# A change to a kernel

A Trainium2 kernel in Tile. Each change is traced through the code before it is run; then its result is given, and at the end why.

## The inputs

From the reference program:

~~~python
D_MODEL = 1024
BATCH = 1
SEQ = 256
DEPTH = 1
CHUNK = 64
SB_BLOCK = 128
SB_HEADS = 8
SB_HEAD_DIM = 64
SB_WIDTH = SB_HEADS * SB_HEAD_DIM
RET_HEADS = 8
RET_QK_DIM = 64
RET_V_DIM = 128
RET_QK_WIDTH = RET_HEADS * RET_QK_DIM
RET_V_WIDTH = RET_HEADS * RET_V_DIM
IN_COLS = 3 * SB_WIDTH + 2 * RET_QK_WIDTH + 2 * RET_V_WIDTH
N_BRANCHES = 2
ROPE_BASE = 10000.0
N_GROUPS = 4
EXPERTS_PER_GROUP = 4
N_EXPERTS = N_GROUPS * EXPERTS_PER_GROUP
TOP_K_IN_GROUP = 2
D_FF_EXPERT = 512
EPS = 1e-6
kernel_name = "hybrid_stickbreak_retention_hmoe"
_drawn_inputs = setup_inputs
def setup_inputs(seed: int = 0) -> dict:
    key = jax.random.key(seed)
    ks = jax.random.split(key, 20)
    f32 = jnp.float32
    def w(k, shape, fan_in):
        return jax.random.normal(k, shape, f32) * (fan_in ** -0.5)
    def gain(k, shape):
        return 1.0 + 0.02 * jax.random.normal(k, shape, f32)
    L = DEPTH
    return {
        "x": jax.random.normal(ks[0], (BATCH, SEQ, D_MODEL), f32),
        "norm_mix_g": gain(ks[1], (L, D_MODEL)),
        "w_in": w(ks[2], (L, D_MODEL, IN_COLS), D_MODEL),
        "w_gate": w(ks[3], (L, D_MODEL, N_BRANCHES * D_MODEL), D_MODEL),
        "b_gate": 0.02 * jax.random.normal(ks[4], (L, N_BRANCHES * D_MODEL), f32),
        "w_sb_out": w(ks[5], (L, SB_WIDTH, D_MODEL), SB_WIDTH),
        "w_ret_out": w(ks[6], (L, RET_V_WIDTH, D_MODEL), RET_V_WIDTH),
        "ret_norm_g": gain(ks[7], (L, RET_V_WIDTH)),
        "w_out": w(ks[8], (L, D_MODEL, D_MODEL), D_MODEL),
        "norm_ffn_g": gain(ks[9], (L, D_MODEL)),
        "w_group_router": w(ks[10], (L, D_MODEL, N_GROUPS), D_MODEL),
        "b_group_router": 0.01 * jax.random.normal(ks[11], (L, N_GROUPS), f32),
        "w_expert_router": w(ks[12], (L, D_MODEL, N_EXPERTS), D_MODEL),
        "b_expert_router": 0.01 * jax.random.normal(ks[13], (L, N_EXPERTS), f32),
        "w_exp_gate": w(ks[14], (L, N_EXPERTS, D_MODEL, D_FF_EXPERT), D_MODEL),
        "w_exp_up": w(ks[15], (L, N_EXPERTS, D_MODEL, D_FF_EXPERT), D_MODEL),
        "w_exp_down": w(ks[16], (L, N_EXPERTS, D_FF_EXPERT, D_MODEL), D_FF_EXPERT),
        "norm_final_g": gain(ks[17], (D_MODEL,)),
    }
def setup_inputs(seed=0):
    import zlib
    import numpy as np
    out = dict(_drawn_inputs(seed))
    spreads = {}
    factors = {'b_gate': 4.699,
     'ret_norm_g': 22.508,
     'b_group_router': 32.787,
     'b_expert_router': 28.134,
     'norm_final_g': 8.255,
     'norm_ffn_g': 7.38}
    for name, (base, spread) in spreads.items():
        noise = np.random.default_rng([zlib.crc32(name.encode()), seed]).standard_normal(out[name].shape)
        drawn = base * np.exp(spread * noise) if base else spread * noise
        out[name] = __import__('jax').numpy.asarray(drawn.astype(out[name].dtype))
    for name, factor in factors.items():
        out[name] = (out[name] * factor).astype(out[name].dtype)
    return out
~~~

## The kernel

This version passes the check below.

~~~python
from contextlib import ExitStack
import numpy as np
import concourse.bass as bass
import concourse.tile as tile
from concourse import mybir
from concourse._compat import with_exitstack
F32 = mybir.dt.float32
F32R = mybir.dt.float32r
BF16 = mybir.dt.bfloat16
I32 = mybir.dt.int32
AF = mybir.ActivationFunctionType
ALU = mybir.AluOpType
AX = mybir.AxisListType
P = 128
T = 256
D = 1024
KC = D // P
NB = T // P
NE = 16
CAP = 64
PLACE = 1024
EPS = 1e-6
SLOTS = 27
LIMIT = [
    (0, 19), (1, 22), (7, 23), (17, 24), (19, 25), (21, 26), (25, 27), (27, 28), (29, 29), (30, 32),
    (39, 33), (43, 34), (45, 40), (47, 41), (49, 42), (51, 43), (52, 46), (53, 47), (55, 48), (56, 49),
    (59, 50), (61, 51), (63, 52),
]
C_NU = 0
C_NO = 128
C_TRI = 256
C_COS = 384
C_SIN = 448
C_LT = 576
C_N = 592
def constants():
    c = np.zeros((P, C_N), np.float32)
    i = np.arange(P)
    c[:, C_NU:C_NU + P] = -(i[:, None] >= i[None, :]).astype(np.float32)
    c[:, C_NO:C_NO + P] = -1.0
    c[:, C_TRI:C_TRI + P] = (i[:, None] < i[None, :]) + PLACE * (i[:, None] == i[None, :])
    half = 32
    inv = np.float32(10000.0) ** (-np.arange(half, dtype=np.float32) / np.float32(half))
    ang = np.arange(T, dtype=np.float32)[:, None] * inv.astype(np.float32)[None, :]
    cos = np.cos(ang.astype(np.float64)).astype(np.float32).reshape(NB, P, half)
    sin = np.sin(ang.astype(np.float64)).astype(np.float32).reshape(NB, P, half)
    c[:, C_COS:C_COS + 64] = cos.transpose(1, 0, 2).reshape(P, 64)
    s2 = np.stack([-sin, sin], axis=2)
    c[:, C_SIN:C_SIN + 128] = s2.transpose(1, 0, 2, 3).reshape(P, 128)
    a = np.arange(4)
    c[:, C_LT:C_LT + 16] = np.where(a[None, :] < a[:, None], 0.0, np.finfo(np.float32).tiny).reshape(1, 16)
    lg = np.log(1.0 - 2.0 ** (-5.0 - np.arange(8.0)))
    s = np.arange(P)[:, None]
    t = np.arange(T)[None, :]
    keep = (s // 64) <= (t // 64)
    dist = np.where(keep, np.abs(t - s), 0)
    dec = np.where(keep[None], np.exp(lg[:, None, None] * dist[None]), 0.0) / 8.0
    dec = dec.transpose(1, 0, 2).reshape(P, 8 * T).astype(np.float32)
    return c, np.ascontiguousarray(dec)
R_MG = 0
R_BG = 8
R_RG = 24
R_FG = 32
R_BR = 40
R_WR = 60
R_GN = 220
R_FP = 228
R_N = 236
def pack(ins):
    w = np.concatenate([ins["w_group_router"][0], ins["w_expert_router"][0]], axis=1)
    b = np.concatenate([ins["b_group_router"][0], ins["b_expert_router"][0]])
    return np.ascontiguousarray(np.concatenate([
        ins["norm_mix_g"][0].reshape(KC, P).T,
        ins["b_gate"][0].reshape(16, P).T,
        ins["ret_norm_g"][0].reshape(8, P).T,
        ins["norm_ffn_g"][0].reshape(8, P).T,
        np.broadcast_to(b[None, :], (P, 20)),
        w.reshape(KC, P, 20).transpose(1, 0, 2).reshape(P, 160),
        ins["norm_final_g"].reshape(8, P).T,
        ins["norm_ffn_g"][0].reshape(4, P, 2).transpose(1, 0, 2).reshape(P, 8),
    ], axis=1))
@with_exitstack
def layer(ctx: ExitStack, tc, cst, dec, prm, x, w_in, w_gate, w_sb_out, w_ret_out,
          w_out, w_exp_gate, w_exp_up, w_exp_down, out):
    nc = tc.nc
    pe, act, dve, pool, sp = nc.tensor, nc.scalar, nc.vector, nc.gpsimd, nc.sync
    tt, stt = dve.tensor_tensor, dve.scalar_tensor_tensor
    PSUM = bass.MemoryType.PSUM
    big = ctx.enter_context(tc.tile_pool(name="big", bufs=1))
    sm = ctx.enter_context(tc.tile_pool(name="sm", bufs=1))
    pp = {"d": ctx.enter_context(tc.tile_pool(name="ps_d", bufs=4, space=PSUM)),
          "m": ctx.enter_context(tc.tile_pool(name="ps_m", bufs=2, space=PSUM))}
    pairs = ExitStack()
    pairs.__enter__()
    ps_z = pairs.enter_context(tc.tile_pool(name="ps_z", bufs=1, space=PSUM))
    ctx.enter_context(tc.manual_schedule())
    free = list(range(SLOTS))
    held = {}
    uid = [0]
    def take(shape=(P, 2048), dt=F32):
        s = free.pop(0)
        uid[0] += 1
        t = big.tile(list(shape), dt, name=f"b{uid[0]}", tag=f"s{s}")
        held[id(t)] = (s, t)
        return t
    def give(*ts):
        for t in ts:
            free.append(held.pop(id(t))[0])
    def small(shape, dt=F32, name=None, bufs=1, tag=None):
        uid[0] += 1
        return sm.tile(list(shape), dt, name=f"{name}_{uid[0]}", tag=tag or name, bufs=bufs)
    def bank(name="d", dt=F32):
        uid[0] += 1
        return pp[name].tile([P, 512 if dt == F32 else 1024], dt, name=f"p{uid[0]}", tag=name)
    def bank2():
        uid[0] += 1
        return ps_z.tile([P, 2, 512], F32, name=f"z{uid[0]}", tag="z")
    loads = []
    raws = {}
    limit, loaded = [0], [0]
    def cols(w, c0, n):
        return w[:, c0:c0 + n].rearrange("(kc p) n -> p kc n", p=P)
    def rows(w, r0, nk, c0, n):
        return w[r0:r0 + nk * P, c0:c0 + n].rearrange("(kc p) n -> p kc n", p=P)
    def plan(key, shape, parts, hook=None):
        loads.append((key, shape, parts, hook))
    def pump():
        while loads and loaded[0] < limit[0] and free:
            key, shape, parts, hook = loads.pop(0)
            t = raws[key] = take(shape)
            loaded[0] += 1
            for i, (at, src) in enumerate(parts):
                sp.dma_start(t[at], src)
                if hook:
                    hook(i)
    def along_k(src, pieces):
        n = src.shape[1] // pieces
        cuts = [slice(i * n, (i + 1) * n) for i in range(pieces)]
        return [((slice(None), c), src[:, c]) for c in cuts]
    def drop(key):
        give(raws.pop(key))
    par = small([P, R_N], F32, "par")
    act.dma_start(par, prm)
    xt = take([P, NB, D])
    cw = take([P, 2048])
    con = cw[:, 0:C_N]
    chunks = [(q, tb) for q in range(2) for tb in range(NB)]
    def load_x(i):
        q, tb = chunks[i]
        sp.dma_start(xt[:, tb, 512 * q:512 * q + 512], x[0, tb * P:(tb + 1) * P, 512 * q:512 * q + 512])
    load_x(0)
    load_x(1)
    ones = small([P, P], BF16, "ones")
    dve.memset(ones, 1.0)
    identr = small([P, P], F32R, "identr")
    ident = cw[:, 2048 - P:2048]
    pool.memset(ident, 1.0)
    pool.affine_select(ident, ident, pattern=[[1, P]], compare_op=ALU.is_equal, fill=0.0, base=0,
                       channel_multiplier=-1)
    dve.tensor_copy(identr, ident)
    ident = identr.bitcast(F32)
    mhalf = small([P, 4], F32, "mhalf")
    pool.memset(mhalf, -0.5)
    def keep_warm(n, name="m"):
        ps = bank(name)
        for _ in range(4 * n):
            pe.matmul(ps[:, 0:P], ones, ones, start=True, stop=True)
    units = []
    def dense_a(tag, w, c0, ncol, rhs, evac, nk=KC):
        width = 2048 // nk
        for r in range(ncol // width):
            key = (tag, r)
            plan(key, [P, nk, width], along_k(cols(w, c0 + r * width, width), 1))
            uw = width // 2
            for j in range(2):
                units.append(dict(key=key, sl=(slice(None), slice(j * uw, (j + 1) * uw)), last=j == 1,
                                  shape=(nk, uw), kind="a", x=rhs, evac=evac,
                                  chunk=(r * width + j * uw) // P))
    def dense_b(tag, w, c0, widths, lhs, evac, pieces=1, hook=None):
        at = 0
        for width in widths:
            nk = 2048 // width
            for r in range(KC // nk):
                key = (tag, at, r)
                plan(key, [P, nk, width], along_k(rows(w, r * nk * P, nk, c0 + at, width), pieces), hook)
                uk = nk // 2
                for j in range(2):
                    units.append(dict(key=key, sl=(slice(uk * j, uk * j + uk), slice(None)), last=j == 1,
                                      shape=(uk, width), kind="b", x=lhs, evac=evac,
                                      cols=slice(at, at + width), k0=r * nk + j * uk))
                pieces, hook = 1, None
            at += width
    xh = take([P, KC, T], F32R)
    xl = take([P, KC, T], F32R)
    X = (xh, xl)
    splits = [take([P, 2, 1024], F32R) for _ in range(3)]
    scr = cw[:, C_N + 704:C_N + 1216]
    split_done = [0]
    views = {}
    def split_parts(i):
        u = units[i]
        raw = raws[u["key"]][:, u["sl"][0], u["sl"][1]]
        hi, lo = [splits[i % 3][:, h, :].rearrange("p (a b) -> p a b", a=u["shape"][0]) for h in range(2)]
        views[i] = (hi, lo)
        act.activation(hi, raw, AF.Copy)
        yield
        tt(lo, raw, hi.bitcast(F32), op=ALU.subtract)
        if u["last"]:
            drop(u["key"])
        split_done[0] += 1
        pump()
        yield
    def split_to(n):
        while split_done[0] <= min(n, len(units) - 1):
            list(split_parts(split_done[0]))
    acc = [None]
    deferred = []
    def kth(x, k):
        return x[k // 4][:, k % 4, :] if isinstance(x, list) else x[:, k, :]
    def mm_unit(i):
        u = units[i]
        wh, wl = views.pop(i)
        h, l = u["x"]()
        nk, width = u["shape"]
        outs = []
        if u["kind"] == "a":
            for c in range(width // P):
                ps = bank()[:, 0:T]
                cs = slice(c * P, (c + 1) * P)
                for k in range(nk):
                    pe.matmul(ps, wh[:, k, cs], h[:, k, :], start=k == 0, stop=False)
                    pe.matmul(ps, wh[:, k, cs], l[:, k, :], start=False, stop=False)
                for k in range(nk):
                    pe.matmul(ps, wl[:, k, cs], h[:, k, :], start=False, stop=k == nk - 1)
                outs.append((u["chunk"] + c, ps))
        else:
            if u["k0"] == 0:
                acc[0] = [bank()[:, 0:width] for _ in range(NB)]
            ps = acc[0]
            for n, (a, b) in enumerate(((h, wh), (l, wh), (h, wl))):
                for j in range(nk):
                    k = u["k0"] + j
                    for tb in range(NB):
                        pe.matmul(ps[tb], kth(a, k)[:, tb * P:(tb + 1) * P], b[:, j, :],
                                  start=n == 0 and k == 0, stop=n == 2 and k == KC - 1)
            if u["k0"] + nk == KC:
                outs.append((u["cols"], ps))
        split_to(i + LA)
        run = deferred[:]
        deferred.clear()
        for f in run:
            f()
        for where, ps in outs:
            u["evac"](where, ps)
    A = {}
    def act_tile(name, shape, dt=F32):
        if name not in A:
            A[name] = take(shape, dt)
        return A[name]
    def rstd_of(ss, n, name):
        r = small(ss.shape, F32, name, bufs=2)
        pool.tensor_scalar(r, ss, 1.0 / n, EPS, op0=ALU.mult, op1=ALU.add)
        r2 = small(ss.shape, F32, name + "p", bufs=2)
        pool.tensor_tensor(r2, r, mhalf[:, 0:ss.shape[-1]], op=ALU.pow)
        return r2
    rx = [None]
    rb = cw[:, C_N + 192:C_N + 192 + 2 * T].rearrange("p (a t) -> p a t", a=2)
    csr = cw[:, C_N:C_N + 192].rearrange("p (b k f) -> p b k f", b=NB, k=3)
    def ev_qk(which):
        def f(c, ps):
            t = act_tile("sbqk", [P, 2, 4, T])
            tt(t[:, which, c, :], ps, rb[:, 1 - which, :], op=ALU.mult)
        return f
    def ev_tok(name, n, func=AF.Copy):
        def f(cs, ps):
            t = act_tile(name, [P, NB, n])
            for tb in range(NB):
                act.activation(t[:, tb, cs], ps[tb], func, scale=rx[0][:, tb:tb + 1])
        return f
    def ev_rot(which):
        def f(cs, ps):
            t = act_tile("rot", [P, 2, NB, 512])
            for tb in range(NB):
                s4 = ps[tb].rearrange("p (h b f) -> p h b f", h=8, b=2)
                d4 = t[:, which, tb, :].rearrange("p (h b f) -> p h b f", h=8, b=2)
                u = scr
                u4 = u.rearrange("p (h b f) -> p h b f", h=8, b=2)
                tt(d4, s4, csr[:, tb, 0:1, None, :].rearrange("p a b f -> p a b f").to_broadcast([P, 8, 2, 32]),
                   op=ALU.mult)
                for b in range(2):
                    tt(u4[:, :, b, :], s4[:, :, 1 - b, :], csr[:, tb, 1 + b:2 + b, :].to_broadcast([P, 8, 32]),
                       op=ALU.mult)
                tt(t[:, which, tb, :], t[:, which, tb, :], u, op=ALU.add)
        return f
    def gate(which, c):
        return act_tile(f"g{c // 4}", [P, 2, 4, T])[:, which, c % 4, :]
    def ev_gate(c, ps):
        g = gate(c // 8, c % 8)
        tt(g, ps, rb[:, 0, :], op=ALU.mult)
        deferred.append(lambda: act.activation(g, g, AF.Sigmoid, bias=par[:, R_BG + c:R_BG + c + 1]))
    w0 = w_in[0]
    dense_b("sbv", w0, 1024, [512], lambda: X, ev_tok("sbv", 512), pieces=2,
            hook=lambda i: [load_x(2), load_x(3)] if i == 0 else None)
    dense_a("sbk", w0, 512, 512, lambda: X, ev_qk(1))
    dense_a("sbq", w0, 0, 512, lambda: X, ev_qk(0))
    dense_b("rq", w0, 1536, [512], lambda: X, ev_rot(0))
    dense_b("rk", w0, 2048, [512], lambda: X, ev_rot(1))
    dense_b("rv", w0, 2560, [512, 512], lambda: X, ev_tok("rvt", D))
    plan("dct", [P, 8, T], [(slice(None), dec.rearrange("p (h t) -> p h t", h=8))])
    dense_b("rg", w0, 3584, [512, 512], lambda: X, ev_tok("rgt", D, AF.Silu))
    u_gate = len(units)
    dense_a("gt", w_gate[0], 0, 2048, lambda: X, ev_gate)
    n_in = len(units)
    comb = []
    def combined():
        return [[t[:, h] for t in comb] for h in range(2)]
    def ev_sb(c, ps):
        g = gate(0, c)
        tt(g, ps, g, op=ALU.mult)
    def ev_ret(c, ps):
        g, g0 = gate(1, c), gate(0, c)
        tt(g, ps, g, op=ALU.mult)
        tt(g, g, g0, op=ALU.add)
        def rest():
            if c % 4 == 0:
                comb.append(take([P, 2, 4, T], F32R))
            hi, lo = [comb[c // 4][:, h, c % 4, :] for h in range(2)]
            act.activation(hi, g, AF.Copy)
            tt(lo, g, hi.bitcast(F32), op=ALU.subtract)
            if c % 4 == 3:
                give(A[f"g{c // 4}"])
        if c == 7:
            rest()
        else:
            deferred.append(rest)
    ssh = small([P, 4, NB], F32, "ssh")
    hn, hT = [], []
    wo_cols = []
    def ev_out(cs, ps):
        for tb in range(NB):
            tt(xt[:, tb, cs], ps[tb], xt[:, tb, cs], op=ALU.add)
        wo_cols.extend(slice(c, c + 256) for c in range(cs.start, cs.stop, 256))
    def kcs(n):
        return range(wo_cols[n].start // P, wo_cols[n].stop // P)
    def transpose_h(n, tbs=range(NB)):
        if len(hT) == n:
            hT.append({})
        for tb in tbs:
            b = bank("m")
            for a, k in enumerate(kcs(n)):
                pe.transpose(b[:, a * P:(a + 1) * P], xt[:, tb, k * P:(k + 1) * P], ident)
            hT[n][tb] = small([P, 2, P], F32, "hT", 2, "pt")
            act.activation(hT[n][tb], b[:, 0:T].rearrange("p (k t) -> p k t", k=2), AF.Copy)
    def squares(n, eng, tbs=range(NB)):
        cs = wo_cols[n]
        for tb in tbs:
            j, v, a = bank("d")[:, 0:cs.stop - cs.start], xt[:, tb, cs], ssh[:, n, tb:tb + 1]
            if eng is act:
                act.activation(j, v, AF.Square, accum_out=a)
            else:
                stt(j, v, 1.0, v, op0=ALU.mult, op1=ALU.mult, accum_out=a)
    def row_part(h, n, tb):
        hi, v = hn[0][:, tb, wo_cols[n]], xt[:, tb, wo_cols[n]]
        if h == 0:
            act.activation(hi, v, AF.Copy)
        else:
            tt(hn[1][:, tb, wo_cols[n]], v, hi.bitcast(F32), op=ALU.subtract)
    def logits(lp, n, tbs=range(NB)):
        for a, k in enumerate(kcs(n)):
            for tb in tbs:
                pe.matmul(lp[:, tb, 0:20], hT[n][tb][:, a, :], wr[:, k, :], start=k == 0,
                          stop=k == KC - 1, skip_group_check=True)
    dense_a("so", w_sb_out[0], 0, 1024, lambda: (A["ysbT"][:, 0], A["ysbT"][:, 1]), ev_sb, nk=4)
    dense_a("ro", w_ret_out[0], 0, 1024, lambda: (A["yrh"], A["yrl"]), ev_ret)
    n1 = len(units)
    n_so = n1 - 8
    dense_b("wo", w_out[0], 0, [512, 256, 256], combined, ev_out)
    NP = NE // 2
    def plan_rows(which, w, i):
        for r in range(4):
            e = [w[0, 2 * i + j][256 * r:256 * r + 256].rearrange("(p k) n -> p k n", k=2) for j in range(2)]
            plan((which, i, r), [P, 2, 2, 512], [((slice(None), j), e[j]) for j in range(2)])
    def plan_down(i):
        for r in range(4):
            e = rows(w_exp_down[0, 2 * i + r // 2], 256 * (r % 2), 2, 0, D)
            cut = (i, r) == (NP - 1, 3)
            plan(("d", i, r), [P, 2, D],
                 [((slice(None), k), e[:, k]) for k in range(2)] if cut else [(slice(None), e)])
    STEPS = [("g", 0), ("u", 0)]
    for i in range(NP - 1):
        if i == 3:
            STEPS += [("d", i), ("g", i + 1), ("u", i + 1)]
        elif i == NP - 2:
            STEPS += [("g", i + 1), ("u", i + 1), ("d", i)]
        else:
            STEPS += [("g", i + 1), ("d", i), ("u", i + 1)]
    STEPS.append(("d", NP - 1))
    n_before = len(loads)
    for which, i in STEPS:
        if which == "d":
            plan_down(i)
        else:
            plan_rows(which, w_exp_gate if which == "g" else w_exp_up, i)
    expert_loads = loads[n_before:]
    key, shape, parts, hook = loads[2]
    loads[2] = (key, shape, parts, lambda i: sp.dma_start(con, cst))
    keep_warm(4)
    limit[0] = LIMIT[0][1]
    pump()
    LA = 3
    xg = take([P, 4, 512])
    def x_turn(i):
        q, tb = chunks[i]
        ps = bank("m")
        for k in range(4):
            c = 4 * q + k
            pe.transpose(ps[:, k * P:(k + 1) * P], xt[:, tb, c * P:(c + 1) * P], ident)
        tt(xg[:, i, :].rearrange("p (k t) -> p k t", k=4), ps.rearrange("p (k t) -> p k t", k=4),
           par[:, R_MG + 4 * q:R_MG + 4 * q + 4][:, :, None].to_broadcast([P, 4, P]), op=ALU.mult)
    def x_part(h, i):
        q, tb = chunks[i]
        return X[h][:, 4 * q:4 * q + 4, tb * P:(tb + 1) * P]
    def x_hi(i):
        act.activation(x_part(0, i), xg[:, i, :].rearrange("p (k t) -> p k t", k=4), AF.Copy)
    def x_lo(i, eng):
        eng.tensor_tensor(x_part(1, i), xg[:, i, :].rearrange("p (k t) -> p k t", k=4), x_part(0, i).bitcast(F32),
                          op=ALU.subtract)
    x_turn(0)
    x_hi(0)
    x_turn(1)
    keep_warm(3)
    x_hi(1)
    x_lo(0, dve)
    x_lo(1, pool)
    first = split_parts(0)
    next(first)
    x_turn(2)
    x_hi(2)
    next(first)
    x_turn(3)
    x_hi(3)
    x_lo(2, pool)
    x_lo(3, pool)
    split_to(1)
    give(xg)
    sq = take([P, NB, D])
    ssx = small([P, NB], F32, "ssx")
    for tb in range(NB):
        stt(sq[:, tb, :], xt[:, tb, :], 1.0, xt[:, tb, :], op0=ALU.mult, op1=ALU.mult, accum_out=ssx[:, tb:tb + 1])
    split_to(LA - 1)
    give(sq)
    rx[0] = rstd_of(ssx, D, "rx")
    tri = small([P, P], BF16, "tri")
    idb = small([P, P], BF16, "idb")
    wr = par[:, R_WR:R_WR + 160].rearrange("p (k e) -> p k e", k=KC)
    lt = small([P, 16], F32, "lt")
    iota = small([P, CAP], F32, "iota")
    def norm_tables():
        ps = bank("m")
        for tb in range(NB):
            pe.transpose(ps[:, tb * P:(tb + 1) * P], rx[0][:, tb:tb + 1].to_broadcast([P, P]), ident)
        act.activation(rb[:, 0, :], ps[:, 0:T], AF.Copy)
        act.activation(rb[:, 1, :], ps[:, 0:T], AF.Copy, scale=0.125)
    def rotary_tables():
        for tb in range(NB):
            r = rx[0][:, tb:tb + 1]
            dve.tensor_scalar(csr[:, tb, 0, :], con[:, C_COS + 32 * tb:C_COS + 32 * tb + 32], r, None, op0=ALU.mult)
            dve.tensor_scalar(csr[:, tb, 1:3, :].rearrange("p a f -> p (a f)"),
                              con[:, C_SIN + 64 * tb:C_SIN + 64 * tb + 64], r, None, op0=ALU.mult)
    def late_consts():
        pool.iota(iota, pattern=[[1, CAP]], base=PLACE, channel_multiplier=0, allow_small_or_imprecise_dtypes=True)
        dve.tensor_copy(tri, con[:, C_TRI:C_TRI + P])
        dve.tensor_copy(lt, con[:, C_LT:C_LT + 16])
        dve.tensor_copy(idb, ident)
        tt(wr, wr, par[:, R_FG:R_FG + 8][:, :, None].to_broadcast([P, KC, 20]), op=ALU.mult)
    def hilo(hi, lo, src):
        act.activation(hi, src, AF.Copy)
        stt(lo, src, 1.0, hi.bitcast(F32), op0=ALU.mult, op1=ALU.subtract)
    def causal(t):
        v = bass.AP(tensor=t.tensor, offset=t.offset, ap=[t.ap[0], [512, 2], [256, 2], [1, P]])
        pool.affine_select(v, v, pattern=[[0, 2], [0, 2], [1, P]], compare_op=ALU.is_ge, fill=0.0,
                           base=-1, channel_multiplier=-1)
    def scores(z, kT, qT, p, chain):
        for sb in range(2):
            for j in range(2):
                r = slice(64 * j, 64 * j + 64)
                o = z[:, j, 0:T] if sb == 0 else z[:, j, T:T + P]
                pe.matmul(o, kT[r, p, sb * P:(sb + 1) * P], qT[r, p, sb * P:T],
                          start=sb == 0 or not chain, stop=not chain, skip_group_check=True)
    def sb_steps():
        tmp = take([P, 2, 2, 512])
        parts = take([P, 2048], F32R)
        nu = parts[:, 1536:1536 + P]
        dve.tensor_copy(nu, con[:, C_NU:C_NU + P])
        s_hi, s_lo = [parts[:, 768 * k:768 * k + 768].rearrange("p (j n) -> p j n", j=2) for k in range(2)]
        sbqk, sbv = A.pop("sbqk"), A.pop("sbv")
        ysbT = act_tile("ysbT", [P, 2, 4, T], F32R)
        Z = {}
        def s1(p):
            z = Z[p] = bank2()
            scores(z, sbqk[:, 1], sbqk[:, 0], p, True)
            e, zz = tmp[:, p % 2, :, 0:384], z[:, :, 0:384]
            act.activation(e, zz, AF.Abs)
            act.activation(e, e, AF.Exp, scale=-1.0)
            act.activation(e, e, AF.Ln, bias=1.0)
            stt(e, zz, 0.0, e, op0=ALU.max, op1=ALU.add)
            causal(tmp[:, p % 2])
        def s1b(p):
            hilo(s_hi, s_lo, tmp[:, p % 2, :, 0:384])
            act.activation(small([P, 1], F32, "early"), mhalf[:, 0:1], AF.Exp)
        def s2(p):
            z, t = Z[p], tmp[:, p % 2]
            for j in range(2):
                for part in (s_hi, s_lo):
                    pe.matmul(z[:, j, 0:384], nu, part[:, j], start=False, stop=False, skip_group_check=True)
                pe.matmul(z[:, j, P:T], con[:, C_NO:C_NO + P], t[:, j, T:384], start=False, stop=True,
                          skip_group_check=True)
            act.activation(t[:, :, 0:384], z[:, :, 0:384], AF.Exp)
            causal(t)
        def s3(p):
            t = tmp[:, p % 2]
            y = bank("m")
            for sb in range(2):
                for j in range(2):
                    h = 2 * p + j
                    pe.matmul(y[64 * j:64 * j + 64, sb * P:T], sbv[:, sb, 64 * h:64 * h + 64],
                              t[:, j, 0:T] if sb == 0 else t[:, j, T:384],
                              start=sb == 0, stop=sb == 1, skip_group_check=True)
            hilo(ysbT[:, 0, p, :], ysbT[:, 1, p, :], y[:, 0:T])
        s1(0)
        yield
        for p in range(4):
            s1b(p)
            yield
            yield
            s2(p)
            yield
            if p < 3:
                s1(p + 1)
            s3(p)
            yield
        give(tmp, parts, sbqk, sbv)
    def ret_steps():
        rot = A.pop("rot")
        rqkT = take([P, 2, 4, T])
        dct = raws.pop("dct")
        for which in range(2):
            for q in range(2):
                ps = bank("m").rearrange("p (c t) -> p c t", c=2)
                for c in range(2):
                    hp = 2 * q + c
                    for tb in range(NB):
                        pe.transpose(ps[:, c, tb * P:(tb + 1) * P], rot[:, which, tb, hp * P:(hp + 1) * P], ident)
                act.activation(rqkT[:, which, 2 * q:2 * q + 2, :], ps, AF.Copy)
                if q == 0:
                    yield
            if which == 0:
                yield
        give(rot)
        rvt, rgt = A.pop("rvt"), A.pop("rgt")
        sig = take([P, NB, D])
        yield
        ws = [sig.rearrange("p b (c n) -> p b c n", c=2)[:, b] for b in range(2)]
        yr = (act_tile("yrh", [P, KC, T], F32R), act_tile("yrl", [P, KC, T], F32R))
        Y = {}
        def r1(p):
            z = bank2()
            scores(z, rqkT[:, 1], rqkT[:, 0], p, False)
            w = ws[p % 2]
            tt(w[:, :, 0:T], z[:, :, 0:T], dct[:, 2 * p:2 * p + 2, :], op=ALU.mult)
            tt(w[:, :, T:384], z[:, :, T:384], dct[:, 2 * p:2 * p + 2, 0:P], op=ALU.mult)
        def r2(p):
            w = ws[p % 2]
            y = bank("d")
            for tb in range(NB):
                for j in range(2):
                    h = 2 * p + j
                    o = y[:, (tb * 2 + j) * P:(tb * 2 + j + 1) * P]
                    hs = slice(h * P, (h + 1) * P)
                    pe.matmul(o, w[:, j, tb * P:(tb + 1) * P], rvt[:, 0, hs], start=True, stop=tb == 0)
                    if tb:
                        pe.matmul(o, w[:, j, T:384], rvt[:, 1, hs], start=False, stop=True)
            act.activation(scr, y, AF.Square)
            ssr = small([P, 4], F32, "ssr", 2)
            dve.tensor_reduce(ssr, scr.rearrange("p (g e) -> p g e", g=4), axis=AX.X, op=ALU.add)
            Y[p] = (y, rstd_of(ssr, 128, "rr"))
        def r2b(p):
            y, rr = Y.pop(p)
            for tb in range(NB):
                for j in range(2):
                    hs = slice((2 * p + j) * P, (2 * p + j + 1) * P)
                    g = tb * 2 + j
                    stt(rgt[:, tb, hs], y[:, g * P:(g + 1) * P], rr[:, g:g + 1], rgt[:, tb, hs],
                        op0=ALU.mult, op1=ALU.mult)
        def r3(p):
            ps = bank("m").rearrange("p (c t) -> p c t", c=2)
            for j in range(2):
                h = 2 * p + j
                for tb in range(NB):
                    pe.transpose(ps[:, j, tb * P:(tb + 1) * P], rgt[:, tb, h * P:(h + 1) * P], ident)
            for j in range(2):
                h = 2 * p + j
                g = par[:, R_RG + h:R_RG + h + 1]
                act.activation(yr[0][:, h, :], ps[:, j, :], AF.Copy, scale=g)
            for j in range(2):
                h = 2 * p + j
                g = par[:, R_RG + h:R_RG + h + 1]
                stt(yr[1][:, h, :], ps[:, j, :], g, yr[0][:, h, :].bitcast(F32), op0=ALU.mult, op1=ALU.subtract)
        for n in range(9):
            if 3 <= n < 7:
                r2b(n - 3)
            if 2 <= n < 6:
                r2(n - 2)
            if n < 4:
                r1(n)
            if n >= 5:
                r3(n - 5)
            if n < 8:
                yield
        give(sig, rqkT, rvt, rgt, dct)
    def set_limit(i):
        limit[0] = max(n for u, n in LIMIT if u <= i)
        pump()
    def step(g):
        return next(g, "end") == "end"
    sbg, retg = sb_steps(), ret_steps()
    sb_done = ret_done = False
    i = 0
    while i < n_in:
        set_limit(i)
        if i == 3:
            norm_tables()
        if i == 8:
            late_consts()
            rotary_tables()
        mm_unit(i)
        i += 1
        if not sb_done and i >= 13:
            sb_done = step(sbg)
        elif sb_done and not ret_done and i >= u_gate - 3:
            ret_done = step(retg)
        pump()
    while not ret_done:
        ret_done = step(retg)
    give(xh, xl, cw)
    while i < n1:
        set_limit(i)
        mm_unit(i)
        i += 1
        if i == n_so:
            give(A["ysbT"])
    give(A["yrh"], A["yrl"])
    hn.append(take([P, NB, D], F32R))
    limit[0] = 10 ** 6
    lp = bank2()
    nu = len(units)
    while i < nu - 1:
        pump()
        mm_unit(i)
        i += 1
        if i == n1 + 5:
            transpose_h(0)
            squares(0, act)
            for tb in range(NB):
                row_part(0, 0, tb)
        if i == nu - 2:
            logits(lp, 0)
            transpose_h(1)
            squares(1, act)
            for tb in range(NB):
                row_part(0, 1, tb)
            give(splits[(i - 1) % 3])
            hn.append(take([P, NB, D], F32R))
            for n in range(2):
                for tb in range(NB):
                    row_part(1, n, tb)
        if i == nu - 1:
            logits(lp, 1)
            give(splits[(i - 1) % 3], comb[0])
            transpose_h(2)
            squares(2, act)
            for tb in range(NB):
                row_part(0, 2, tb)
            for tb in range(NB):
                row_part(1, 2, tb)
            for n in (1, 2):
                pool.tensor_tensor(ssh[:, 0, :], ssh[:, 0, :], ssh[:, n, :], op=ALU.add)
            pool.tensor_scalar(ssh[:, 0, :], ssh[:, 0, :], 1.0 / D, EPS, op0=ALU.mult, op1=ALU.add)
    pump()
    wh, wl = views.pop(i)
    wo_cols.append(units[i]["cols"])
    cs = wo_cols[3]
    h, l = combined()
    prods = [(a, b, j) for a, b in ((h, wh), (l, wh), (h, wl)) for j in range(4)]
    rh2 = small([P, 2, NB], F32, "rh")
    rh = rh2[:, 1, :]
    L = small([P, NB, 20], F32, "L")
    L5 = L.rearrange("p b (g e) -> p b g e", g=5)
    E5 = [P, 5, 4, 4]
    cmp = small([P, 96], F32, "cmp")
    n5 = small([P, NB, 5, 4], F32, "n5")
    gl, en = L[:, :, 0:4], n5[:, :, 1:5, :]
    mask = small([P, NB, 4, 4], BF16, "mask")
    mk = mask.rearrange("p b g e -> p b (g e)")
    either = small([P, NB, 8], BF16, "either")
    rank = small([P, NB, 8], F32, "rank")
    def last_products(tb, n0, n1):
        for n in range(n0, n1):
            a, b, j = prods[n]
            pe.matmul(acc[0][tb], kth(a, 4 + j)[:, tb * P:(tb + 1) * P], b[:, j, :], start=False,
                      stop=n == len(prods) - 1)
    def residual(tb):
        tt(xt[:, tb, cs], acc[0][tb], xt[:, tb, cs], op=ALU.add)
    def row_norm(tb):
        squares(3, dve, [tb])
        yield
        stt(rh2[:, 0, tb:tb + 1], ssh[:, 3, tb:tb + 1], 1.0 / D, ssh[:, 0, tb:tb + 1], op0=ALU.mult, op1=ALU.add)
        pool.tensor_tensor(rh[:, tb:tb + 1], rh2[:, 0, tb:tb + 1], mhalf[:, 0:1], op=ALU.pow)
        yield
    def choose(tb):
        stt(L[:, tb, :], lp[:, tb, 0:20], rh[:, tb:tb + 1], par[:, R_BR:R_BR + 20], op0=ALU.mult, op1=ALU.add)
        yield
        c = cmp[:, 0:80]
        c5 = c.rearrange("p (g i j) -> p g i j", g=5, i=4)
        tt(c5, L5[:, tb][:, :, None, :].to_broadcast(E5), L5[:, tb][:, :, :, None].to_broadcast(E5), op=ALU.subtract)
        yield
        c = c.rearrange("p (a b) -> p a b", b=16)
        tt(c, c, lt[:, None, :].to_broadcast([P, 5, 16]), op=ALU.is_ge)
        dve.tensor_reduce(n5[:, tb].rearrange("p g i -> p (g i)"), cmp[:, 0:80].rearrange("p (a j) -> p a j", j=4),
                          axis=AX.X, op=ALU.add)
        stt(mask[:, tb], en[:, tb], 2.0, n5[:, tb, 0, :][:, :, None].to_broadcast([P, 4, 4]), op0=ALU.is_lt,
            op1=ALU.is_gt)
        m2 = mk[:, tb].rearrange("p (i j) -> p i j", j=2)
        tt(either[:, tb], m2[:, :, 0], m2[:, :, 1], op=ALU.max)
        yield
    def onehot(k, tb, rank):
        pt = small([P, 4, CAP], F32R, "pt", 2)
        tt(pt, iota[:, None, :].to_broadcast([P, 4, CAP]),
           rank[:, 4 * k:4 * k + 4][:, :, None].to_broadcast([P, 4, CAP]), op=ALU.is_equal)
        return pt
    last_products(0, 0, 12)
    residual(0)
    row_part(0, 3, 0)
    list(row_norm(0))
    row_part(1, 3, 0)
    last_products(1, 0, 2)
    logits(lp, 2)
    last_products(1, 2, 6)
    transpose_h(3, [0])
    last_products(1, 6, 12)
    logits(lp, 3, [0])
    residual(1)
    row_part(0, 3, 1)
    transpose_h(3, [1])
    give(comb[1], splits[i % 3])
    xgt = take([P, KC, T])
    pump()
    def rows_onto(q, tb):
        for h in range(2):
            pe.matmul(F[q][tb], identr, hn[h][:, tb, 512 * q:512 * q + 512], start=h == 0, stop=False,
                      skip_group_check=True)
    best, norm = choose(0), row_norm(1)
    next(best)
    next(norm)
    next(best)
    next(norm)
    next(best)
    F = [[bank("d") for _ in range(NB)] for _ in range(2)]
    rows_onto(0, 0)
    logits(lp, 3, [1])
    rp = [bank("m") for _ in range(NB)]
    pe.matmul(rp[0][:, 0:8], tri, either[:, 0, :], start=True, stop=True)
    pe.matmul(rp[1][:, 0:8], ones, either[:, 0, :], start=True, stop=False)
    rows_onto(0, 1)
    rows_onto(1, 0)
    act.activation(rank[:, 0, :], rp[0][:, 0:8], AF.Copy)
    list(choose(1))
    pe.matmul(rp[1][:, 0:8], tri, either[:, 1, :], start=False, stop=True)
    pe.matmul(rp[1][:, 8:16], ones, either[:, 0, :], start=True, stop=False)
    pe.matmul(rp[1][:, 8:16], ones, either[:, 1, :], start=False, stop=True)
    pt0 = [onehot(0, tb, rp[tb]) for tb in range(NB)]
    row_part(1, 3, 1)
    give(xt)
    pump()
    cmax = small([P, 1], F32, "cmax")
    cnt = small([P, 1], I32, "cnt")
    act.activation(rank[:, 1, :], rp[1][:, 0:8], AF.Copy)
    dve.tensor_reduce(cmax, rp[1][:, 8:16], axis=AX.X, op=ALU.max)
    dve.tensor_copy(cnt, cmax)
    sel = small([P, NB, 4], F32, "sel")
    dve.tensor_scalar(sel, n5[:, :, 0, :], 0.0, None, op0=ALU.is_equal)
    def selb(tb):
        return sel[:, tb, :, None].to_broadcast([P, 4, 4])
    pairs.close()
    pairs.__enter__()
    ctx.push(pairs)
    pp["g"] = pairs.enter_context(tc.tile_pool(name="ps_g", bufs=2, space=PSUM, reuse_waits="tile"))
    fp = par[:, R_FP:R_FP + 8]
    cm = small([P, NB, NP, 3], F32, "cm")
    cmb = small([P, NB, NP, 3, 3], BF16, "cmb")
    y2, work, gs = [], {}, {}
    def features(c2, c):
        return slice(256 * c2 + c, 256 * c2 + 256, 2)
    def gather(k, pt, cs=range(4)):
        for c2 in cs:
            ps = bank("m").rearrange("p (c s) -> p c s", c=2)
            for tb in range(NB):
                for h in range(2):
                    for c in range(2):
                        pe.matmul(ps[:, c, :], hn[h][:, tb, features(c2, c)], pt[tb].rearrange("p e s -> p (e s)"),
                                  start=c == 0 and tb == 0 and h == 0, stop=c == 1 and tb == 1 and h == 1,
                                  skip_group_check=True)
            tt(xgt[:, 2 * c2:2 * c2 + 2, :], ps,
               fp[:, 2 * c2:2 * c2 + 2][:, :, None].to_broadcast([P, 2, 2 * P]), op=ALU.mult)
    def places(i):
        pb = work["pb"].rearrange("p (b e s) -> p b e s", b=NB, e=2)
        for tb in range(NB):
            tt(pb[:, tb], iota[:, None, :].to_broadcast([P, 2, CAP]),
               rank[:, tb, i:i + 1][:, :, None].to_broadcast([P, 2, CAP]), op=ALU.is_equal)
    def tables(i):
        pb = work["pb"].rearrange("p (b e s) -> p b (e s)", b=NB, e=2)
        gp = bank("m")[:, 0:9]
        for tb in range(NB):
            pe.matmul(gp, pb[:, tb], cmb[:, tb, i].rearrange("p a c -> p (a c)"), start=tb == 0, stop=tb == 1)
        g = gs[i] = small([P, 4], F32, "share", bufs=2)
        dve.tensor_reduce(g[:, 1:4], gp.rearrange("p (a c) -> p c a", a=3), axis=AX.X, op=ALU.add)
        for j in range(2):
            r = slice(64 * j, 64 * j + 64)
            tt(g[r, 0:1], g[r, 2 + j:3 + j], g[r, 1:2], op=ALU.mult)
        ps = bank("m", BF16)
        for tb in range(NB):
            pe.transpose(ps[:, tb * P:(tb + 1) * P], pb[:, tb], idb)
        act.activation(work["S"][i % 2], ps[:, 0:T], AF.Copy)
    def after(key):
        drop(key)
        if not work and key == ("u", 0, 0):
            w = take([P, 2048])
            work.update(b=w[:, 0:512], ht=[w[:, 512 + 512 * k:1024 + 512 * k].rearrange("p (f s) -> p f s", f=4)
                                           for k in range(2)],
                        pb=w[:, 1536:1664].bitcast(BF16))
        if not y2 and key == ("u", 0, 1):
            w = take([P, 2048], F32R)
            y2.append(w[:, 0:1024].rearrange("p (h n) -> p h n", h=2))
            work["S"] = [w[:, 1024 + T * k:1024 + T * k + T] for k in range(2)]
        pump()
    def proj(i, which, ps, hook):
        o = 64 * (i % 4)
        for r in range(4):
            if hook:
                hook(r)
            w = raws[(which, i, r)]
            for k in range(2):
                c = 2 * r + k
                for j in range(2):
                    pe.matmul(ps[64 * j:64 * j + 64, :], xgt[:, c, o:o + 64], w[:, j, k, :],
                              start=c == 0, stop=c == KC - 1)
            after((which, i, r))
    def gate(i, hook=None):
        g = bank("g")
        proj(i, "g", g, hook)
        return g
    def silu(i, g):
        act.activation(work["b"], g, AF.Silu, scale=gs[i][:, 1:2])
    def up(i, hook=None):
        u = bank("g")
        proj(i, "u", u, hook)
        stt(work["b"], u, gs[i][:, 0:1], work["b"], op0=ALU.mult, op1=ALU.mult)
    def hidden(i):
        hps = bank("m").rearrange("p (f s) -> p f s", f=4)
        for f in range(4):
            pe.transpose(hps[:, f, :], work["b"][:, f * P:(f + 1) * P], ident)
        act.activation(work["ht"][i % 2], hps, AF.Copy)
    def down(i, hook=None):
        ht = work["ht"][i % 2]
        ys = [(bank(b), cs) for b, cs in zip("gm", pieces(i))]
        for r in range(4):
            if hook:
                hook(r)
            w = raws[("d", i, r)]
            j = r // 2
            for y, cs in ys:
                for k in range(2):
                    f = 2 * (r % 2) + k
                    for q in range(2):
                        pe.matmul(y[64 * q:64 * q + 64, cs], ht[:, f, 64 * j:64 * j + 64],
                                  w[:, k, 512 * q + cs.start:512 * q + cs.stop],
                                  start=r == 0 and k == 0, stop=r == 3 and k == 1)
            after(("d", i, r))
        for y, cs in ys:
            hilo(y2[0][:, 0, cs], y2[0][:, 1, cs], y[:, cs])
    def pieces(i):
        n = 2 if i == NP - 1 else 1
        return [slice(512 // n * c, 512 // n * (c + 1)) for c in range(n)]
    def scatter(i, last=False):
        for cs in pieces(i):
            for h in range(2):
                for tb in range(NB):
                    for q in range(2):
                        r = slice(64 * q, 64 * q + 64)
                        pe.matmul(F[q][tb][:, cs], work["S"][i % 2][r, tb * P:(tb + 1) * P], y2[0][r, h, cs],
                                  start=False, stop=last and h == 1 and cs.stop == 512, skip_group_check=True)
    def shares():
        one = [cmp[:, 32 * k:32 * k + 32].rearrange("p (b g e) -> p b g e", b=NB, g=4) for k in range(2)]
        for k in range(2):
            for tb in range(NB):
                stt(one[k][:, tb], en[:, tb], float(k), selb(tb), op0=ALU.is_equal, op1=ALU.mult)
        v = small([P, 2, NB], F32, "v")
        pr = cmp[:, 64:96].rearrange("p (b e) -> p b e", b=NB)
        of = [o.rearrange("p b g e -> p b (g e)") for o in one]
        for k in range(2):
            tt(pr, L[:, :, 4:20], of[k], op=ALU.mult)
            dve.tensor_reduce(v[:, k, :], pr, axis=AX.X, op=ALU.add)
        gm = small([P, NB, 1], F32, "gm")
        dve.tensor_reduce(gm, gl, axis=AX.X, op=ALU.max)
        gd = small([P, NB, 4], F32, "gd")
        tt(gd, gl, gm.to_broadcast([P, NB, 4]), op=ALU.subtract)
        act.activation(gd, gd, AF.Exp)
        e2 = small([P, NB], F32, "e2")
        tt(e2, v[:, 1, :], v[:, 0, :], op=ALU.subtract)
        act.activation(e2, e2, AF.Exp)
        yield
        gs = small([P, NB], F32, "gs")
        dve.tensor_reduce(gs, gd, axis=AX.X, op=ALU.add)
        den = small([P, NB], F32, "den")
        stt(den, e2, 1.0, gs, op0=ALU.add, op1=ALU.mult)
        dve.reciprocal(den, den)
        yield
        for tb in range(NB):
            c = cm[:, tb, :, 1:3]
            pairs = "p (i j) -> p i j"
            stt(pr[:, tb, :], of[1][:, tb, :], e2[:, tb:tb + 1], of[0][:, tb, :], op0=ALU.mult, op1=ALU.add)
            dve.tensor_scalar(c, pr[:, tb, :].rearrange(pairs, j=2), den[:, tb:tb + 1], None, op0=ALU.mult)
            dve.tensor_copy(cm[:, tb, :, 0:1], rh[:, tb:tb + 1][:, :, None].to_broadcast([P, NE // 2, 1]))
        yield
        for a in range(3):
            part = cmb[:, :, :, a, :].rearrange("p b i c -> p (b i) c")
            rest = cm.rearrange("p b i c -> p (b i) c")
            dve.tensor_copy(part, rest)
            if a < 2:
                tt(rest, rest, part, op=ALU.subtract)
        yield
    def head(first):
        pt = pt0 if first else [onehot(0, tb, rank[:, tb, :]) for tb in range(NB)]
        parts = shares() if first else iter(())
        gather(0, pt, [0])
        def ahead(r):
            if r < 3:
                gather(0, pt, [r + 1])
            next(parts, None)
        def early(r):
            if first and r == 0:
                rows_onto(1, 1)
            if r == 1:
                places(0)
            if r == 2:
                tables(0)
                silu(0, g0)
        g0 = gate(0, ahead)
        up(0, early)
        for i in range(1, NP):
            def in_gate(r):
                if r == 2:
                    tables(i)
                    if i != 4:
                        hidden(i - 1)
            def in_up(r):
                if r == 2 and i < NP - 1:
                    scatter(i - 1)
                if r == 2 and i == NP - 1:
                    for q in range(2):
                        final_gain(q)
            if i == 4:
                pt = [onehot(1, tb, rank[:, tb, :]) for tb in range(NB)]
                gather(1, pt, [0, 1])
                hidden(3)
                gather(1, pt, [2, 3])
                down(3)
            places(i)
            g = gate(i, in_gate)
            silu(i, g)
            if first and i == 2:
                most.append(nc.values_load(cnt[0:1, 0:1], min_val=0, max_val=T))
            if i != 4 and i < NP - 1:
                down(i - 1)
            up(i, in_up)
    def tail():
        i = NP - 1
        def in_first(r):
            if r == 2:
                hidden(i)
        def in_second(r):
            if r == 1:
                scatter(i - 1)
        down(i - 1, in_first)
        down(i, in_second)
    final = []
    def final_gain(q):
        if len(final) < 2:
            if not final:
                final.append(take([P, 2048])[:, 0:D])
            ps = bank("m")
            for k in range(4):
                c = R_GN + 4 * q + k
                pe.transpose(ps[:, k * P:(k + 1) * P], par[:, c:c + 1].to_broadcast([P, P]), ident)
            act.activation(final[0][:, 512 * q:512 * q + 512], ps, AF.Copy)
            if q == 1:
                final.append(take([P, NB, D]))
    halves = [slice(0, 512), slice(512, D)]
    def finish():
        o = final[1]
        gfin = final[0]
        ssf = small([P, NB, 2], F32, "ssf")
        rf = [small([P, 2], F32, f"rf{tb}") for tb in range(NB)]
        scatter(NP - 1, True)
        for tb in range(NB):
            for q in range(2):
                act.activation(o[:, tb, halves[q]], F[q][tb], AF.Square, scale=D ** -0.5, accum_out=ssf[:, tb, q:q + 1])
            tt(o[:, tb, halves[0]], F[0][tb], gfin[:, halves[0]], op=ALU.mult)
            stt(rf[tb][:, 0:1], ssf[:, tb, 0:1], EPS, ssf[:, tb, 1:2], op0=ALU.add, op1=ALU.add)
            pool.tensor_tensor(rf[tb][:, 1:2], rf[tb][:, 0:1], mhalf[:, 0:1], op=ALU.pow)
        for tb in range(NB):
            r = rf[tb][:, 1:2]
            act.activation(o[:, tb, halves[0]], o[:, tb, halves[0]], AF.Copy, scale=r)
            act.dma_start(out[0, tb * P:(tb + 1) * P, halves[0]], o[:, tb, halves[0]])
            stt(o[:, tb, halves[1]], F[1][tb], r, gfin[:, halves[1]], op0=ALU.mult, op1=ALU.mult)
            sp.dma_start(out[0, tb * P:(tb + 1) * P, halves[1]], o[:, tb, halves[1]])
    most = []
    head(True)
    assert not loads
    kept = (dict(raws), dict(held), list(free))
    with tc.If(most[0] <= CAP) as fits:
        tail()
        finish()
    with fits.Else():
        for d, k in zip((raws, held), kept):
            d.clear()
            d.update(k)
        tail()
        free[:] = kept[2]
        with tc.For_i(0, T // CAP - 1, 1):
            dve.tensor_scalar(rank, rank, -float(CAP), None, op0=ALU.add)
            loads.extend(expert_loads)
            pump()
            scatter(NP - 1)
            head(False)
            tail()
        finish()
_INS = ["x", "w_in", "w_gate", "w_sb_out", "w_ret_out", "w_out",
        "w_exp_gate", "w_exp_up", "w_exp_down"]
_OUT = (1, T, D)
def kernel(**inputs):
    import concourse.bacc as _bacc
    from concourse.bass_utils import run_bass_kernel_spmd as _run
    ins = {k: np.ascontiguousarray(v) for k, v in inputs.items()}
    cst, dec = constants()
    feed = {"cst": cst, "dec": dec, "prm": pack(ins)}
    feed.update({f"in_{k}": ins[k] for k in _INS})
    nc = _bacc.Bacc("TRN2", target_bir_lowering=False, num_devices=1, dynamic_dma_scratch_size=1024)
    args = [nc.dram_tensor(k, a.shape, mybir.dt.from_np(a.dtype), kind="ExternalInput").ap()
            for k, a in feed.items()]
    args.append(nc.dram_tensor("out_0", _OUT, F32, kind="ExternalOutput").ap())
    with tile.TileContext(nc) as tc:
        layer(tc, *args)
    r = _run(nc, [feed], core_ids=[0])
    return r.results[0]["out_0"]
~~~

## The check

Each version is built for the chip and then run in the instruction-level simulator with its race detector on. The run must end, and the outputs must be finite and agree with the reference within bounds. A version can fail by a data race, a semaphore race, a deadlock, NaN or inf, wrong values, a read of memory that it has not written, or a refusal by the build. The simulator fills memory that was never written with NaN and refuses most reads of bytes that still belong to an earlier tile. Tile gives a tile its slot at its first write; tiles of one tag take their slots in the order in which the code first writes them, while other ready work may be reordered; a deadlock over slots is found when the kernel is built.

## Change 1, to the kernel above

~~~diff
--- before.py
+++ after.py
@@ -365,10 +365,21 @@
             act.activation(hi, v, AF.Copy)
         else:
             tt(hn[1][:, tb, wo_cols[n]], v, hi.bitcast(F32), op=ALU.subtract)
+    def logits_early(lp, n):
+        for a, k in enumerate(kcs(n)):
+            for tb in range(NB):
+                g = 32 * tb
+                pe.matmul(lp[g:g + 20, 1, P:2 * P], wr[:, k, :], hT[n][tb][:, a, :], start=k == 0, stop=k == 5,
+                          skip_group_check=True, tile_position=(0, g))
+    def logits_turn(lp, part):
+        for tb in range(NB):
+            g = 32 * tb
+            pe.matmul(lp[:, tb, 0:20], part[g:g + 20, :], ident[g:g + 20, g:g + 20], start=True, stop=False,
+                      skip_group_check=True, tile_position=(g, 0))
     def logits(lp, n, tbs=range(NB)):
         for a, k in enumerate(kcs(n)):
             for tb in tbs:
-                pe.matmul(lp[:, tb, 0:20], hT[n][tb][:, a, :], wr[:, k, :], start=k == 0,
+                pe.matmul(lp[:, tb, 0:20], hT[n][tb][:, a, :], wr[:, k, :], start=False,
                           stop=k == KC - 1, skip_group_check=True)
     dense_a("so", w_sb_out[0], 0, 1024, lambda: (A["ysbT"][:, 0], A["ysbT"][:, 1]), ev_sb, nk=4)
     dense_a("ro", w_ret_out[0], 0, 1024, lambda: (A["yrh"], A["yrl"]), ev_ret)
@@ -664,7 +675,7 @@
             for tb in range(NB):
                 row_part(0, 0, tb)
         if i == nu - 2:
-            logits(lp, 0)
+            logits_early(lp, 0)
             transpose_h(1)
             squares(1, act)
             for tb in range(NB):
@@ -675,7 +686,7 @@
                 for tb in range(NB):
                     row_part(1, n, tb)
         if i == nu - 1:
-            logits(lp, 1)
+            logits_early(lp, 1)
             give(splits[(i - 1) % 3], comb[0])
             transpose_h(2)
             squares(2, act)
@@ -744,9 +755,13 @@
     list(row_norm(0))
     row_part(1, 3, 0)
     last_products(1, 0, 2)
-    logits(lp, 2)
+    logits_early(lp, 2)
+    part = small([P, P], F32, "part", 2, "pt")
+    for g in (0, 32):
+        act.activation(part[g:g + 20, :], lp[g:g + 20, 1, P:2 * P], AF.Copy)
     last_products(1, 2, 6)
     transpose_h(3, [0])
+    logits_turn(lp, part)
     last_products(1, 6, 12)
     logits(lp, 3, [0])
     residual(1)
~~~

### Trace

**Step 1. The hunks.**
- Hunk 1a adds `logits_early`: matmuls into `lp[g:g+20, 1, 128:256]`, g = 0 and 32, `wr` stationary, `hT` moving, column tile (0, g).
- Hunk 1b adds `logits_turn`: matmuls from `part[g:g+20]` and `ident[g:g+20, g:g+20]` into `lp[:, tb, 0:20]`, `start=True`, row tile (g, 0).
- Hunk 1c sets `start=False` in `logits`.
- Hunks 2 and 3 replace `logits` by `logits_early` for n = 0 and 1.
- Hunk 4 does the same for n = 2, adds tile `part` (tag "pt", bufs 2), two ScalarE copies out of `lp`, and the call of `logits_turn`.

**Step 2. Layout of `lp`.** `bank2()` gives `[P, 2, 512]` fp32, so `lp[:, 0]` is bank A and `lp[:, 1]` is bank B. The early sums lie in bank B, columns 128..255, partitions 0..19 (quadrant 0, tb 0) and 32..51 (quadrant 1, tb 1). The final logits lie in columns 0..19 of A (tb 0) and B (tb 1).

**Step 3. Shapes and k range.** The widths `[512, 256, 256]` make `wo_cols` 0:256, 256:512, 512:768, 768:1024, so `kcs` gives k = 0,1 / 2,3 / 4,5 / 6,7. `logits_early` runs k = 0..5 and `stop=k == 5` marks its last trip. `wr[:, k, :]` is [128, 20] and `hT[n][tb][:, a, :]` is [128 features, 128 tokens], so the output is [20, 128], the transposed partial logits. The output starts at partition g, equal to the column tile, as the Trainium skill, TensorE: Matmul & The Clock Gate, requires. In `logits_turn`, both operands start at partition g, equal to the row tile; `part.T @ I20` is [128, 20]. `ident` is `identr.bitcast(F32)`, whose diagonal block is an identity. All operands are fp32.

**Step 4. Does tb 1's `start` wipe tb 0's group in bank B?** The order at k = 0 is tb 0 (start), tb 1 (start). The Trainium skill, PSUM — Partial Sum Buffer, states that a first matmul clears the bits of its bank only on the quadrants it writes. M = 20 at partition 32 covers quadrant 1 alone, so quadrant 0 keeps its bits. Trips k = 1..5 add in each quadrant. Between the calls nothing else writes `lp`; `transpose_h` and `squares` use banks "m" and "d". The sums are whole at k = 5.

**Step 5. Who writes `part` before it is read?** The two activations write `part[0:20]` and `part[32:52]` from exactly the regions of step 4, and `logits_turn` reads only those rows. Input and output start at the same partition, 0 or 32. ScalarE reads PSUM and writes SBUF, both legal. No unwritten byte is touched.

**Step 6. `logits_turn` and the bits.** tb 0 starts bank A on all four quadrants and writes columns 0..19. tb 1 starts bank B, clearing the bits of the early sums, which only the copies need, and those come earlier in the code; the tb 1 matmul also reads `part[32:52]` and shares the bank with both ScalarE reads, which Tile orders. Then `logits(lp, 3, ...)` adds k = 6, 7 with `start=False` onto columns whose bits are set, and stops at k = 7. The value is the same sum over eight chunks. The two row tiles write different banks, so they do not collide with each other. The later full-array matmuls into A and B follow with twelve minus six `last_products` matmuls or more between them, in TensorE program order.

**Step 7. Slots of tag "pt".** The tag has two slots and is shared by `hT`, `part` and the `onehot` tiles. The size stays at 1024 bytes per partition, since `part` needs 512. First writes in code order:
1. `hT[0][0]`, `hT[0][1]`: both slots; released by `logits_early(lp, 0)`.
2. `hT[1][0]`, `hT[1][1]`: written after that call; released by `logits_early(lp, 1)`.
3. `hT[2][0]`, `hT[2][1]`: released by `logits_early(lp, 2)`.
4. `part`: first written after that call, both slots free; last reader `logits_turn`.
5. `hT[3][0]`: written in `transpose_h(3, [0])` while `part` is live; it takes the second slot. Two live tiles, two slots.
6. `logits_turn` releases `part`; `logits(lp, 3, [0])` releases `hT[3][0]`.
7. `hT[3][1]`: a slot is free; last reader `logits(lp, 3, [1])`.
8. `pt0[0]`, `pt0[1]`: written after `choose(1)`, which follows that reader.

Does a cycle form at item 5? The copy into `hT[3][0]` needs a slot freed by `logits_early(lp, 2)`, not by `logits_turn`, provided the slot given is a free one. With strict alternation, `part` follows `hT[2][0]`, `hT[3][0]` follows `hT[2][1]`, `hT[3][1]` follows `part`, `pt0[0]` follows `hT[3][0]`, `pt0[1]` follows `hT[3][1]`. Each predecessor's last reader stands earlier in the code, so either policy proceeds without a wait on a later instruction.

**Step 8. Engine neighbours.** On ScalarE the two copies sit between `row_part(0, 3, 0)` and the `hT[3][0]` copy, and wait only on `logits_early(lp, 2)`. On TensorE that call needs `hT[2]`, written in the loop. `logits_turn` waits on the copies, which are earlier in the code. Every wait points backwards.

**Step 9. Bank B between engines.** The copies read B after the last early matmul into the region; the g = 0 copy reads quadrant 0 while tb 1's k = 5 matmul writes quadrant 1, and that matmul is earlier in the code, under Tile's same-bank ordering within `lp`. `choose(0)` reads bank A after `logits(lp, 3, [0])`; `logits(lp, 3, [1])` writes bank B. No unordered pair of engines remains.

**Step 10. Column tile followed by row tile in bank B.** The early matmuls use all rows at column tiles 0 and 32; the turn for tb 1 uses row tile 32. Between them lies the chain matmul, ScalarE copy, matmul, so the early writes are complete before the turn begins. `logits(lp, 3, [0])` writes bank A after the row-tile-0 turn, separated by `last_products(1, 6, 12)`; the same TensorE page states that matmuls start and end in program order. How the race detector treats a 32-row tile followed by a full-array write to that bank is not shown by the printed lines.

**Step 11. Weighing.** Values, written bytes, slots and bits all close. The riskiest new access is `logits_turn`'s `start=True` write into bank B, closed by its read of `part[g:g + 20, :]`, which places it after the copies. Residual risks, in order: a race report on row-tiled writes in step 10, then a build refusal of the tiled fp32 matmuls with 20 rows or columns. The forecast is a pass.

Verdict before the run: it passes the check (chance of passing: 72 in 100).

### Result

The version passed the check. It also gave the right result on a Trainium2 chip.

## Why change 1 passed

A near version failed with a data race:

~~~text
PsumBankConflict: PSUM bank conflict (core 0): PE WRITE(z192_2089) and the earlier PE WRITE(z192_2089) both use PSUM bank 6, partitions 0-31, and nothing orders them: the earlier instruction is PE instruction #1567 and engine PE is only synchronized with PE instructions through #1560. PSUM collision: two Tensor Engine matmuls from different row tiles (stationary operands at SBUF partitions 0 and 64, tiling mode 32x128) write the same PSUM bank quadrant (partitions 0-127 and 0-127) without ordering. The PE array runs different row tiles of one tiling mode concurrently; on trn2 this is NRT error 1004 (PSUM_COLLISION) at 4 or more fp32 columns per matmul and silently wrong sums at 1-2 columns.
[cut]
~~~

From that version to this one:

~~~diff
--- before.py
+++ after.py
@@ -369,13 +369,12 @@
         for a, k in enumerate(kcs(n)):
             for tb in range(NB):
-                g = 32 * (2 * a + tb)
-                pe.matmul(lp[g:g + 20, 1, P:2 * P], wr[:, k, :], hT[n][tb][:, a, :], start=n == 0, stop=n == 2,
+                g = 32 * tb
+                pe.matmul(lp[g:g + 20, 1, P:2 * P], wr[:, k, :], hT[n][tb][:, a, :], start=k == 0, stop=k == 5,
                           skip_group_check=True, tile_position=(0, g))
     def logits_turn(lp, part):
-        for a in range(2):
-            for tb in range(NB):
-                g = 32 * (2 * a + tb)
-                pe.matmul(lp[:, tb, 0:20], part[g:g + 20, :], ident[g:g + 20, g:g + 20], start=a == 0, stop=False,
-                          skip_group_check=True, tile_position=(g, 0))
+        for tb in range(NB):
+            g = 32 * tb
+            pe.matmul(lp[:, tb, 0:20], part[g:g + 20, :], ident[g:g + 20, g:g + 20], start=True, stop=False,
+                      skip_group_check=True, tile_position=(g, 0))
     def logits(lp, n, tbs=range(NB)):
         for a, k in enumerate(kcs(n)):
@@ -759,5 +758,5 @@
     logits_early(lp, 2)
     part = small([P, P], F32, "part", 2, "pt")
-    for g in range(0, P, 32):
+    for g in (0, 32):
         act.activation(part[g:g + 20, :], lp[g:g + 20, 1, P:2 * P], AF.Copy)
     last_products(1, 2, 6)
~~~

The weak place is `logits_turn`: its matmuls take 20-row operands and so run as row tiles. The deciding rule stands in the Trainium skill, PSUM — Partial Sum Buffer, and in the message alike: TensorE writes from different row tiles of one tiling mode into one bank quadrant collide, and queue order does not separate them.

Here `g = 32 * tb` and the output `lp[:, tb, 0:20]` follow the same index. Row tile 0 writes the bank `lp[:, 0]`, row tile 32 writes `lp[:, 1]`, one matmul each. That is possible because `logits_early` sums k = 0..5 in one quadrant per token block (`start=k == 0, stop=k == 5`).

The near version used `g = 32 * (2 * a + tb)` and looped over `a` in `logits_turn`, giving g = 0, 32, 64, 96 into banks tb = 0, 1, 0, 1. Rows 0 and 64 both wrote `lp[:, 0, 0:20]` on partitions 0-127. The message names stationary operands at partitions 0 and 64 in mode 32x128, and among the matmuls into a `z` tile only those of `logits_turn` have operands of 32 rows or fewer, so the pair is those two matmuls and bank 6 is `lp[:, 0]`. At 20 fp32 columns the message predicts error 1004 on trn2; no chip run of that version is shown. This version gave the right result on a chip.

The trace in hindsight. Step 6 decided it: "The two row tiles write different banks". Step 11 named the `start=True` write into bank B as the riskiest access, while the near version's run puts the danger in the pairing of row tile and bank. Steps 6 and 10 leaned on program order, which does not separate row tiles; the message limits the hazard to "one tiling mode", and the pass settles step 10's doubt about the full-array write after a row tile. The build doubt over 20-row fp32 tiles is settled too. Steps 6 and 9 rested on Tile's same-bank ordering, which no printed line shows.

To carry over. When a change adds matmuls whose operands start at different 32-partition offsets, list row tile against PSUM bank and quadrant for every trip. Two row tiles of one tiling mode that write one bank quadrant need a real wait or an explicit drain between them.
